# A change to a kernel

A Trainium2 kernel in raw Bass. Each change is traced through the code before it is run; then its result is given, and at the end why.

## The inputs

From the reference program:

~~~python
D_MODEL = 1024
BATCH = 1
SEQ = 256
DEPTH = 2
HEAD_DIM = 64
ROPE_THETA = 10000.0
EPS = 1e-6
Q_BLOCK = 128
A_HEADS = 4
MOBA_BLOCK = 256
MOBA_TOPK = 3
B_HEADS = 8
B_KV_HEADS = 2
WINDOW = 128
C_HEADS = 4
C_HALF = HEAD_DIM // 2
N_BRANCH = 3
D_FF = 2816
CONV_W = 3
A_W = A_HEADS * HEAD_DIM
B_QW = B_HEADS * HEAD_DIM
B_KVW = B_KV_HEADS * HEAD_DIM
C_W = C_HEADS * HEAD_DIM
IN_SIZES = (A_W, A_W, A_W, B_QW, B_KVW, B_KVW, C_W, C_W, C_W, N_BRANCH * D_MODEL)
IN_COLS = sum(IN_SIZES)
SPLIT_POINTS = tuple(np.cumsum(IN_SIZES)[:-1].tolist())
RWKV_HEADS = 8
RWKV_HEAD_DIM = 64
RWKV_WIDTH = RWKV_HEADS * RWKV_HEAD_DIM
DECAY_LORA = 64
AAA_LORA = 64
GATE_LORA = 128
RWKV_GN_EPS = 64e-5
RWKV_COLS = 3 * RWKV_WIDTH + DECAY_LORA + AAA_LORA + GATE_LORA
CONF_WIDTH = 256
CONF_CONV_WIDTH = 31
CONF_COLS = 2 * CONF_WIDTH
SHORT_WIDTH = 256
SHORT_CONV_WIDTH = 3
SHORT_COLS = 3 * SHORT_WIDTH
N_BRANCHES = 3
GATE_COLS = N_BRANCHES * D_MODEL
N_EXPERTS = 8
TOP_K = 2
def setup_inputs(seed=0):
    out = dict(first_inputs(seed))
    for name, value in second_inputs(seed + 1).items():
        if name != "x":
            out[name + "_2"] = value
    return out
def setup_inputs(seed=0):
    import zlib
    import numpy as np
    out = dict(_drawn_inputs(seed))
    spreads = {}
    factors = {'qn_a': 7.883,
     'kn_a': 8.0,
     'qn_b': 8.0,
     'kn_b': 8.0,
     'sinks': 7.046,
     'qn_c': 3.396,
     'kn_c': 3.256,
     'subln': 3.274,
     'conv_b': 4.725,
     'rwkv_w2_2': 8.0,
     'rwkv_a0_2': 5.546,
     'rwkv_k_k_2': 43.535,
     'rwkv_k_a_2': 7.489,
     'rwkv_ln_g_2': 30.483,
     'rwkv_ln_b_2': 29.517,
     'conf_dw_b_2': 5.206,
     'conf_ln_g_2': 21.696,
     'conf_ln_b_2': 23.408}
    for name, (base, spread) in spreads.items():
        noise = np.random.default_rng([zlib.crc32(name.encode()), seed]).standard_normal(out[name].shape)
        drawn = base * np.exp(spread * noise) if base else spread * noise
        out[name] = __import__('jax').numpy.asarray(drawn.astype(out[name].dtype))
    for name, factor in factors.items():
        out[name] = (out[name] * factor).astype(out[name].dtype)
    return out
~~~

## The kernel

This version passes the check below. Parts that the changes do not touch are left out, as marked.

~~~python
from contextlib import ExitStack
import numpy as np
import concourse.bass as bass
from concourse import mybir
F32 = mybir.dt.float32
F32R = mybir.dt.float32r
ALU = mybir.AluOpType
ACT = mybir.ActivationFunctionType
AX = mybir.AxisListType
P = 128
SEQ = 256
TB = SEQ // P
D = 1024
KT = D // P
DEPTH = 2
FF = 2816
FJ = FF // 256
# ... lines 18 to 20 left out
HD = 64
N_QK = 13
CHUNK = 64
KAPPA = float(np.exp(-0.5))
# ... lines 25 to 31 left out
N_PROJ = 4
N_OUT = 4
LAYER1 = N_IN1 + N_PROJ + N_OUT + 3 * FJ
# ... lines 35 to 37 left out
MIX2_0 = DEPTH * LAYER1
FFN_0 = MIX2_0 + MIX2
# ... lines 40 to 74 left out
def homes():
    aside = {}
    for l in range(DEPTH):
        for n in range(2):
            aside[l * LAYER1 + N_IN1 + n] = RING + n
            aside[(MIX2_0, MIX2_1)[l] + N_IN2 + N_PROJ + n] = RING + n
    out = []
    for u in range(MOE_0):
        out.append(aside.get(u, sum(v not in aside for v in range(u)) % RING))
# ... lines 84 to 94 left out
def param_names():
    n = Names()
    for l in range(DEPTH):
        for name, w in (("attn_norm", 8), ("mlp_norm", 8), ("q_gain", N_QK), ("subln", 1), ("sinks", 8), ("lam", 128),
                        ("conv_w", 3 * 44), ("conv_b", 44)):
            n.add(f"{name}{l}", w)
        for name, w in (("mu", 14), ("w0", 4), ("a0", 4), ("k_k", 4), ("k_a", 4), ("r_k", 4), ("conf_dw", 62),
                        ("conf_b", 2), ("conf_g", 2), ("conf_lb", 2), ("short_dw", 6), ("lora", 512), ("g2", 512)):
            n.add(f"{name}{l}", w)
    n.add("router", KT * N_EXP)
# ... lines 105 to 111 stand in the diff
    return n
PAR = param_names()
CST = const_names()
class Steps:
    def __init__(self, sem, known, where):
        self.sem, self.known, self.where = sem, known, where
        self.now, self.steps, self.kind, self.start = 0, {}, "once", 0
    def done(self, *key):
        key = self._named(key)
        self.now += 1
        self.steps[key] = (self.kind, self.now - self.start)
        return self.sem, 1
    def _value(self, kind, n, lag=0):
        if kind == "once":
            return n
        base, per = self.known.get("base", 1), self.known.get("per", 1)
        if kind == "turn":
            return self.where["turn"] * per + (base - lag * per + n)
        return self.where["turns"] * per + (base + n)
    def _named(self, key):
        return (*key, "last turn") if self.where.get("last") else key
    def of(self, *key):
        last = self._named(key)
        key = last if last in self.steps or last in self.known else key
        return self.sem, self._value(*(self.steps.get(key) or self.known.get(key, ("once", 1))))
# ... lines 137 to 143 left out
        self.kind, self.start = "turn", self.now
        self.steps["base"] = self.now
    def again(self):
        self.steps["per"] = self.now - self.start
        self.now = self.start
    def leave(self):
        self.kind, self.start = "after", self.now
        self.where["turn"], self.where["last"] = self.where["turns"], True
def emit(nc, known, stream, par_d, cst_d, rows_d, x_d, out_d, n_stages):
    turn_rows_d = nc.dram_tensor("turn_rows", (SEQ, D), F32).ap()
    ctx = ExitStack()
    with ctx:
        def sb(name, width):
            return ctx.enter_context(nc.sbuf_tensor(name, [P, -(-width // 8) * 8], F32))[:, 0:width]
        where = {"turn": None, "turns": None, "last": False}
        def steps(name):
            return Steps(ctx.enter_context(nc.semaphore(name)), known.get(name, {}), where)
# ... lines 161 to 175 left out
        Z = sb("Z", 21504)
# ... lines 177 to 200 left out
        banks = [ctx.enter_context(nc.psum_tensor(f"bank{i}", [P, 512], F32))[:, :] for i in range(8)]
# ... lines 202 to 204 left out
        def ct(name, i=0, n=None):
            a, w = CST.at[name]
            return cst[:, a + i:a + (w if n is None else i + n)]
        small_at = {}
        def sm(name, width):
            if name not in small_at:
                used = sum(w for _, w in small_at.values())
                assert used + width <= 512
# ... lines 213 to 218 stand in the diff
        G = steps("pool_done")
        s_head = ctx.enter_context(nc.semaphore("head_loaded"))
        s_const = ctx.enter_context(nc.semaphore("const_loaded"))
        s_par = ctx.enter_context(nc.semaphore("par_loaded"))
        s_x = [ctx.enter_context(nc.semaphore(f"x{tb}_loaded")) for tb in range(TB)]
        s_norm_rows = ctx.enter_context(nc.semaphore("norm_rows_loaded"))
        s_group_rows = ctx.enter_context(nc.semaphore("group_rows_loaded"))
        s_out = ctx.enter_context(nc.semaphore("out_stored"))
        s_rows_kept = ctx.enter_context(nc.semaphore("rows_kept"))
        s_rows_asked = ctx.enter_context(nc.semaphore("rows_asked"))
        s_gathered = ctx.enter_context(nc.semaphore("rows_gathered"))
        s_slot = [ctx.enter_context(nc.semaphore(f"slot{i}_loaded")) for i in range(RING + 2)]
        s_moe_slot = [ctx.enter_context(nc.semaphore(f"moe_slot{i}_loaded")) for i in range(MOE_RING)]
        block = ctx.enter_context(nc.Block())
# ... lines 233 to 256 left out
        def cols3(i):
            return slice(i * P, (i + 1) * P)
        QK_TILES = {0: 0, 1: 1, 2: 2, 3: 3, 6: 4, 7: 5, 8: 6, 9: 7, 10: 8, 12: 9, 13: 10, 14: 11, 15: 12}
        QK_PAIRS = [(0, 2), (2, 2), (4, 2), (6, 2), (8, 1), (9, 2), (11, 2)]
# ... lines 261 to 266 left out
        for h in range(4):
            for c in range(2):
                JOBS.append((f"c{c}", h, 6 + h // 2, 64 * (h % 2), 9 + h // 2, 11 + h // 2, 64 * (h % 2) + 32 * c, 32,
                             384 + h * 64))
        PAIRS = [(JOBS[2 * t], JOBS[2 * t + 1]) for t in range(len(JOBS) // 2)]
        N_PAIRS = len(PAIRS)
        PAIR_UNIT = [0, 1, 3, 4, 5, 6, 7]
# ... lines 274 to 279 stand in the diff
            return 4 * c if c < 9 else 36 + 8 * (c - 9)
        def norm_cols(i):
            c, m = QK_PAIRS[i]
            return slice(norm_at(c), norm_at(c) + m * TB * tile_heads(c))
        def attention_schedule():
            out, step_at = [], [2 * k for k in STEP_IN]
            def step(half):
                if half not in step_at:
                    return
                t = step_at.index(half)
# ... lines 290 to 299 left out
            for k in range(N_IN1):
                if k - 3 in PAIR_UNIT and QK_PAIRS[PAIR_UNIT.index(k - 3)][0] in KEY_TILES:
                    out.append(("spread", PAIR_UNIT.index(k - 3)))
                out.append(("half", 2 * k))
                if k - 2 in PAIR_UNIT:
                    out.append(("rotate", PAIR_UNIT.index(k - 2)))
                    out.append(("sumsq", PAIR_UNIT.index(k - 2)))
# ... lines 307 to 341 left out
        qk = Z[:, 0:N_QK * SEQ]
# ... lines 343 to 346 left out
        rot = Z[:, o + 2048:o + 3072].rearrange("p (b n) -> p b n", b=2)
# ... lines 348 to 350 left out
        cs = rot[:, 0, :]
# ... lines 352 to 380 left out
        row_at = ctx.enter_context(nc.sbuf_tensor("row_at", [P, 8], mybir.dt.uint32))[:, 0:1]
        turn_cells = ctx.enter_context(nc.sbuf_tensor("turn_cells", [1, 2 + MORE], mybir.dt.int32))[:, :]
# ... lines 383 to 397 left out
        BR, BA, KR, KA = (slice(64 * i, 64 * i + 64) for i in range(4))
# ... lines 399 to 414 left out
        def halves(v):
            return v.rearrange("p (b n) -> p b n", n=SEQ)
        def grow(v, shape, axis):
            return v.unsqueeze(axis).broadcast_to(shape)
        def load_turns(eng):
            eng.wait_ge(*V.of("turns"))
            where["turns"] = eng.value_load(turn_cells[0:1, 0:1], min_val=N_EXP - 1, max_val=N_EXP - 1 + MORE)
        @block.sync
        def _(sp):
            x_rows, out_rows = (d.rearrange("(b p) n -> p b n", p=P) for d in (x_d, out_d))
            sp.dma_start(xr[:, 0, :], x_rows[:, 0, :]).then_inc(s_x[0], 16)
            sizes = [(par, par_d, PAR.at["attn_norm0"][1], PAR.at["mu0"][0], s_par),
                     (cst, cst_d, CST.at["ident"][1], CST.at["chunk"][0], s_const)]
            for to, src, w, _, _ in sizes:
                sp.dma_start(to[:, 0:w], src[:, 0:w]).then_inc(s_head, 16)
# ... lines 430 to 435 stand in the diff
                    split = any(f <= user < f + FFN for f in ffn_starts)
                    sp.wait_ge(*(V.of("lo", user) if split else T.of("unit", user)))
# ... lines 438 to 443 stand in the diff
                        sp.dma_start(to[:, w:x], src[:, w:x]).then_inc(sem, 16)
                if u == N_IN1:
                    for to, src, w, x, sem in sizes:
                        sp.dma_start(to[:, x:], src[:, x:]).then_inc(sem, 16)
            if n_stages == 4:
                def load(i, expert):
                    sp.dma_start(moe_slot(i), stream[expert * FFN + (MOE_0 + i)]).then_inc(s_moe_slot[MOE_SLOT.at[i]], 16)
# ... lines 451 to 455 left out
                def turn(n, peeled, expert, next_expert):
                    where["turn"] = n
                    for i in range(2, FFN + 2):
                        user = MOE_SLOT.last_user(i)
                        if user >= 2:
                            sp.wait_ge(*V.of("moe_lo", user))
                        elif peeled:
                            sp.wait_ge(*(V.of("first_lo", user) if user >= 0 else first_free(i)))
                        else:
                            sp.wait_ge(*V.before("moe_lo", user % FFN))
# ... lines 466 to 469 left out
                def further(n):
                    return sp.value_load(turn_cells[0:1, bass.ds(n - (N_EXP - 1), 1)], min_val=0, max_val=N_EXP - 1)
                for i in range(2):
                    sp.wait_ge(*first_free(i))
                    load(i, 0)
                turn(0, True, 0, 1)
                with sp.Fori(1, N_EXP - 1) as n:
                    turn(n, False, n, n + 1)
                load_turns(sp)
                turn(N_EXP - 1, False, N_EXP - 1, sp.value_load(turn_cells[0:1, 1:2], min_val=0, max_val=N_EXP - 1))
                with sp.If(N_EXP - 1 < where["turns"]):
                    with sp.Fori(N_EXP, where["turns"] + 1) as n:
                        turn(n, False, further(n), further(n + 1))
                where["last"] = True
            for tb in range(TB):
                sp.wait_ge(*(V.of("x2", 1, tb) if n_stages == 4 else V.of("final")))
                sp.dma_start(out_rows[:, tb, :], xr[:, tb, :]).then_inc(s_out, 16)
            if n_stages >= 3:
                sp.wait_ge(*G.of("final"))
            sp.wait_ge(s_out, 32)
        @block.tensor
        def _(pe):
            where["last"] = False
            mm = nc.tensor.matmul
            def turn_block(src, tag, l, tb, ready, free=None):
                pe.wait_ge(*ready)
                for k in range(KT):
# ... lines 497 to 499 left out
                    t = nc.tensor.transpose(turn_bank(k)[:, at:at + P], src[:, tb, k * P:(k + 1) * P], ct("ident"))
# ... lines 501 to 519 left out
            def turn_first(tag, l):
                pe.wait_ge(*A.of("first_tokens", tag, l))
                for c in range(2):
                    for tb in range(TB):
                        r = nc.tensor.transpose(banks[2][:, c * SEQ + tb * P:c * SEQ + (tb + 1) * P],
                                                first_tokens[:, tb * SEQ + c * P:tb * SEQ + (c + 1) * P], ct("ident"))
# ... lines 526 to 532 left out
            def features_split(bank, w, x, halves=(0, 1)):
                for c in halves:
                    for k in range(KT):
                        at = slice(k * 256 + c * P, k * 256 + (c + 1) * P)
# ... lines 537 to 568 left out
            def project(l, blk, splits, u0, last_ready, bank_free=None, last_turned=None):
# ... lines 570 to 573 left out
                for n, (c, b) in enumerate(BRANCHES[blk]):
# ... lines 575 to 577 left out
                    elif bank_free:
# ... lines 579 to 596 left out
            def project_out(l, blk, u0):
# ... lines 598 to 600 left out
                for n, c, tb, half in steps:
# ... lines 602 to 612 left out
                    elif (n, c) == (3, 1):
                        r.then_inc(*T.done("rows", blk, l, tb, half))
                T.same(("rows", blk, l, 1, 1), ("unit", u))
            def block1(l):
                u0 = l * LAYER1
# ... lines 618 to 636 left out
                for kind, n in SCHED:
                    if kind == "half":
                        half(n // 2, n % 2)
                    elif kind == "sumsq":
                        c, m = QK_PAIRS[n]
                        if l == 0 and n == 0:
                            pe.wait_ge(s_const, 16)
                        pe.wait_ge(*A.of("square", l, c + m - 1))
                        if n >= 1:
                            pe.wait_ge(*A.of("qrms", l, n - 1))
                        for j in range(c, c + m):
                            for tb in range(TB):
                                at = norm_at(j) + tb * tile_heads(j)
                                r = mm(banks[6][:, at:at + tile_heads(j)], squares[:, j * SEQ + tb * P:j * SEQ + (tb + 1) * P],
                                       ct("ones64")[:, 0:P:HD] if c < 9 else ct("ones32")[:, 0:P:32], start=True, stop=True)
                        r.then_inc(*T.done("sumsq", l, n))
# ... lines 653 to 666 stand in the diff
                            r = nc.tensor.transpose(banks[3][:, tb * P:(tb + 1) * P], vb_rows[:, tb * P:(tb + 1) * P], ct("ident"))
                        r.then_inc(*T.done("vb", l))
                    elif kind == "score":
                        pe.wait_ge(*G.of("roped", l, PAIR_OF[PAIRS[n][0][4]]))
                        pe.wait_ge(*V.of("key_normed", l, PAIR_OF[PAIRS[n][0][5]]))
                        if n:
                            pe.wait_ge(*V.of("masked", l, n - 1 if n < 3 else n - 2))
                        if n >= 3 and br_pairs(n - 3):
                            pe.wait_ge(*A.of("probT", l, n - 3))
                        if n == 3:
                            pe.wait_ge(*A.of("qrms", l, len(QK_PAIRS) - 1))
                            pe.wait_ge(*V.of("key_normed", l, len(QK_PAIRS) - 1))
                        for late in range(2):
                            for bank, (br, h, ot, ob, qt, kt, base, kk_, vc) in zip(score_banks(n), PAIRS[n]):
                                q = qk[base:base + kk_, qt * SEQ:(qt + 1) * SEQ]
                                k = qk[base:base + kk_, kt * SEQ:(kt + 1) * SEQ]
# ... lines 683 to 686 left out
                    elif kind == "turn":
# ... lines 688 to 690 left out
                        for j in ((0, 1) if br_pairs(n) else (1,)):
                            for i in range(3):
                                at = 3 * j + i if br_pairs(n) else i
                                r = nc.tensor.transpose(banks[2][:, at * P:(at + 1) * P] if at < 4 else turned_late(n, at - 4),
                                                        prob[:, (n + 1) % 3, j, cols3(i)], ct("ident"))
                        r.then_inc(*T.done("turnp", l, n))
                    elif kind == "value" and values_in(n):
# ... lines 698 to 709 left out
                for i in range(2):
# ... lines 711 to 713 left out
                    r = mm(banks[0][:, i * SEQ:(i + 1) * SEQ], ct("ones64"), cs[:, i * SEQ:(i + 1) * SEQ],
# ... lines 715 to 723 left out
                for (kind, j), n in FFN_UNIT.items():
# ... lines 725 to 732 left out
                        if j >= 2:
                            pe.wait_ge(*V.of("conv", kind, l, j - 2))
                        r = features_split(banks[4 + 2 * (j % 2) + (kind == "up")], *ffn_parts(n))
                    r.then_inc(*T.done("unit", u))
                    T.same((kind, l, j), ("unit", u))
                    if n == 1:
# ... lines 739 to 751 stand in the diff
                    u = FFN_0 + n
                    if n == 0:
                        continue
                    pe.wait_ge(*V.of("lo", u))
                    if kind == "down":
                        pe.wait_ge(*V.of("dense_hidden", j))
# ... lines 758 to 768 left out
            def rwkv(l, fill, conformer):
                tc = nc.tensor
                def heads_and_chunks(hs):
                    return [(h, slice(64 * c, 64 * c + 64)) for h in hs for c in range(2)]
# ... lines 773 to 783 left out
                for i in range(2):
                    mm(banks[i], ct("ones64"), flat(t3)[:, i * 512:(i + 1) * 512], start=True, stop=True)\
# ... lines 786 to 788 left out
                for x, src, ready in ((2, v_, V.of("shift", l, 5)), (0, b_, V.of("bn", l)), (1, k_, V.of("kt", l))):
                    pe.wait_ge(*ready)
                    for tb in range(TB):
                        if n >= 2:
                            pe.wait_ge(*A.of("tm", l, n - 2))
                        elif n == 0:
                            pe.wait_ge(*V.of("kkms", l))
                        for t in range(4):
                            r = tc.transpose(banks[2 + n % 2][:, t * P:(t + 1) * P], src[:, t, tb * P:(tb + 1) * P],
                                             ct("ident"))
# ... lines 799 to 802 left out
                for tb in range(TB):
                    for t in range(4):
                        r = mm(banks[0][:, tb * 8 + 2 * t:tb * 8 + 2 * t + 2], t0[:, t, tb * P:(tb + 1) * P],
                               ct("heads2"), start=True, stop=True)
# ... lines 807 to 811 left out
                for p in range(TB):
# ... lines 813 to 816 left out
                    def quarters():
                        for c in range(2):
                            for odd in range(2):
                                yield c, odd, slice(64 * c, 64 * c + 64), slice(64 * odd, 64 * odd + 64)
# ... lines 821 to 838 left out
                    for lv in range(5):
                        inner, outer = level_fill(p, lv)
                        for g in range(2):
                            hs = range(4 * g, 4 * g + 4)
                            if lv == 0:
                                pe.wait_ge(*G.of("tri1", l, p, g))
# ... lines 845 to 847 left out
                            pe.wait_ge(*G.of("off", l, p, lv, g))
# ... lines 849 to 853 left out
                        for g in range(2):
                            hs = range(4 * g, 4 * g + 4)
                            pe.wait_ge(*(V.of("inv", l, p, lv - 1, g) if lv else G.of("first", l, p, g)))
# ... lines 857 to 983 left out
            if n_stages == 4:
# ... lines 985 to 990 left out
                mm(three[:, 2, :], ct("ones"), sel[:, 1, 0:8], start=False, stop=True).then_inc(*T.done("places"))
# ... lines 992 to 1004 left out
                def turn(n, peeled, last=False):
# ... lines 1006 to 1019 left out
                    def turn_hidden(j):
# ... lines 1021 to 1023 left out
                        for c in range(2):
                            r = nc.tensor.transpose(banks[6][:, c * P:(c + 1) * P], hid_m[:, j % 2, c * P:(c + 1) * P],
                                                    ct("ident"))
                            if c == 0 and peeled and j in SCATTER:
                                r.then_inc(*T.done("scattered", SCATTER.index(j)))
# ... lines 1029 to 1068 left out
                                r = nc.tensor.transpose(banks[7][:, tb * P:(tb + 1) * P], pickw[:, tb, :], ct("ident"))
# ... lines 1070 to 1099 left out
        def _(sc):
# ... lines 1101 to 1157 left out
            def block1(l):
# ... lines 1159 to 1188 left out
                def unit(n):
# ... lines 1190 to 1198 left out
                    elif n == 5:
                        act_(qk[:, 8 * SEQ:9 * SEQ], bank[:, 0:SEQ], ACT.Copy, scale=pr(f"q_gain{l}", 8)).then_inc(*A.done("q8", l))
                        act_(squares[:, 8 * SEQ:9 * SEQ], bank[:, 0:SEQ], ACT.Square).then_inc(*A.done("square", l, 8))
                        act_(vb_rows, bank[:, SEQ:2 * SEQ], ACT.Copy).then_inc(*A.done("in1", l, n))
                    elif n < 9:
                        c = QK_TILES[2 * n]
                        act_(squares[:, c * SEQ:(c + 2) * SEQ], bank, ACT.Square).then_inc(*A.done("square", l, c + 1))
# ... lines 1206 to 1211 left out
                for kind, n in SCHED:
# ... lines 1213 to 1219 left out
                    if kind == "sumsq":
                        c, m = QK_PAIRS[n]
                        sc.wait_ge(*T.of("sumsq", l, n))
                        dim = HD if c < 9 else 32
# ... lines 1224 to 1252 left out
                    elif kind == "turn":
# ... lines 1254 to 1256 left out
                        to = probTs[turned_to(n)]
                        if br_pairs(n):
                            act_(to[:, 0:512], banks[2], ACT.Copy).then_inc(*A.done("probT", l, n))
# ... lines 1260 to 1262 left out
                        else:
                            act_(to[:, (n % 2) * 384:(n % 2 + 1) * 384], banks[2][:, 0:384], ACT.Copy).then_inc(*A.done("probT", l, n))
# ... lines 1265 to 1329 left out
            def mixer(l, u0):
# ... lines 1331 to 1393 left out
                sc.wait_ge(*G.of("cumex", l))
# ... lines 1395 to 1463 left out
            if n_stages == 4:
# ... lines 1465 to 1477 left out
                def turn(n, peeled, last=False):
# ... lines 1479 to 1487 left out
                    for half in range(2):
                        if peeled:
                            act_(y_hi[:, half:half + 1], ct("ones", 0, 1), ACT.Copy).then_inc(*A.done("y", half))
# ... lines 1491 to 1539 left out
        def _(ve):
# ... lines 1541 to 1610 left out
            def rms_apply(tag, l, tb):
                ve.wait_ge(*G.of("rstd", tag, l, tb))
# ... lines 1613 to 1661 left out
            def block1(l):
                u0 = l * LAYER1
# ... lines 1664 to 1675 left out
                def quarter(n, q, hi, ready):
                    at = slice(q * 512, (q + 1) * 512)
# ... lines 1678 to 1698 left out
                lam_init = 0.8 - 0.6 * float(np.exp(-0.3 * l))
# ... lines 1700 to 1716 left out
                def qk_norm(i):
                    ve.wait_ge(*A.of("qrms", l, i))
                    v.reciprocal(norms[:, norm_cols(i)], norms[:, norm_cols(i)]).then_inc(*V.done("qrstd", l, i))
                    c, m = QK_PAIRS[i]
                    if c in KEY_TILES:
# ... lines 1722 to 1724 left out
                                      grow(norms[:, norm_cols(i)], [P, n, m * SEQ // n], 2)).then_inc(*V.done("wide_norms", l, i))
                def key_norm(i):
                    c, m = QK_PAIRS[i]
                    k = qk[:, c * SEQ:(c + m) * SEQ]
                    ve.wait_ge(*T.of("spread", l, i))
                    ve.wait_ge(*G.of("roped", l, i))
                    v.tensor_tensor(k, k, banks[7][:, 0:m * SEQ], ALU.mult).then_inc(*V.done("key_normed", l, i))
# ... lines 1732 to 1741 stand in the diff
                    if kind == "half" and n % 2 == 0 and n:
                        split(n // 2 + 1)
                    if kind == "sumsq":
                        qk_norm(n)
                    if kind == "spread":
                        key_norm(n)
                    if kind == "vb":
                        lambda_sums()
                    if kind == "rotate":
# ... lines 1751 to 1758 left out
                    blocks = (slice(0, 128), slice(128, 384))
                    if kind == "score":
                        mask = ct("window" if br == "b" else "causal")
# ... lines 1762 to 1781 left out
                    elif kind == "norm":
# ... lines 1783 to 1826 left out
                def second_split(i):
                    if i:
                        for q in ((0, 1) if i == 4 else (i + 1,) if i < 3 else ()):
                            at = slice(q * 512, (q + 1) * 512)
# ... lines 1831 to 1863 left out
            def layer_norm(tag, l, out_key, ready, add, lo=None):
# ... lines 1865 to 1883 left out
                def scale(tb):
                    ve.wait_ge(*G.of("lnrstd", tag, l, tb))
# ... lines 1886 to 1918 left out
            def mixer(l, u0):
# ... lines 1920 to 1986 left out
                ve.wait_ge(*G.of("cumex", l))
# ... lines 1988 to 2043 left out
                def group_norm_end(tb):
                    o, og = rwo[:, tb, :], heads_of(rwo, tb)
                    ve.wait_ge(*G.of("grstd", l, tb))
# ... lines 2047 to 2075 left out
                for p in range(TB):
                    for pair in range(2):
                        for odd in range(2):
# ... lines 2079 to 2082 left out
                            v.tensor_tensor(gram[:, at:at + 2, :].rearrange("p h (w n) -> p (h w) n", w=2),
                                            banks[2 * pair + odd].rearrange("p (q n) -> p q n", q=4),
                                            grow(ct("chunk"), [P, 4, P], 1), ALU.mult).then_inc(*V.done("gram", l, p, pair, odd))
                    for g in range(2):
# ... lines 2087 to 2089 left out
                        v.tensor_tensor(tri[:, 4 * g:4 * g + 4, :], banks[g][:, 0:256].rearrange("p (h n) -> p h n", h=4),
                                        grow(ct("first"), [P, 4, 64], 1), ALU.mult).then_inc(*V.done("first", l, p, g))
# ... lines 2092 to 2171 left out
            if n_stages == 4:
# ... lines 2173 to 2246 left out
                v.tensor_tensor(which, mine, grow(ct("slots", 0, 8), [P, MORE, 8], 1), ALU.mult).then_inc(*V.done("which"))
# ... lines 2248 to 2261 left out
                def y_low(half, key):
                    at = slice(half * 512, (half + 1) * 512)
                    v.scalar_tensor_tensor(out=y_lo[:, at], in0=banks[half], scalar=sm("slot_weight", 1),
                                           in1=y_hi[:, at].bitcast(F32), op0=ALU.mult, op1=ALU.subtract).then_inc(*key)
                def turn(n, peeled, last=False):
                    where["turn"] = n
# ... lines 2268 to 2280 left out
                    for i in range(2, FFN + 2):
                        at = i % FFN
                        if i == 4:
                            for half in range(2):
                                ve.wait_ge(*A.of("y", half))
                                if peeled:
                                    v.tensor_copy(y_lo[:, half:half + 1], ct("ones", 0, 1)).then_inc(*V.done("y", half))
# ... lines 2288 to 2294 left out
                        if kind == "far":
# ... lines 2296 to 2298 left out
                            elif not peeled:
# ... lines 2300 to 2302 left out
                        if kind == "far" and j:
                            hT(j - 1)
                            if j - 1 in SCATTER:
                                accumulate(SCATTER.index(j - 1))
# ... lines 2307 to 2328 left out
                with ve.Fori(1, where["turns"]) as n:
                    turn(n, False)
                V.leave()
                turn(where["turns"], False, True)
# ... lines 2333 to 2346 left out
        def _(po):
            where["last"] = False
            g = nc.gpsimd
            def own():
                po.wait_ge(*G.last())
# ... lines 2352 to 2354 left out
            def rms(tag, l):
                for tb in range(TB):
                    po.wait_ge(*V.of("rms", tag, l, tb))
                    power(sm("rstd", 2)[:, tb:tb + 1], sm("ms", 2)[:, tb:tb + 1], G.done("rstd", tag, l, tb))
            def block1(l):
                rms("b1", l)
                def roped(i):
# ... lines 2362 to 2368 stand in the diff
                    g.tensor_tensor(q, q, rot[:, i % 2, 0:w], ALU.add).then_inc(*G.done("roped", l, i))
                for i in range(len(QK_PAIRS)):
                    roped(i)
                if l == 0:
                    load_norm_rows(0, 0)
                    load_group_rows(0)
                rms("f1", l)
            def ln(tag, l, key):
                for tb in range(TB):
                    po.wait_ge(*V.of("lnvar", tag, l, tb))
                    power(sm("rstd", 2)[:, tb:tb + 1], sm("ms", 2)[:, tb:tb + 1], G.done("lnrstd", tag, l, tb))
                po.wait_ge(*V.of(key, l, TB - 1))
# ... lines 2381 to 2386 left out
            def mixer(l, u0):
                def group_rstd(tb):
                    po.wait_ge(*V.of("gms", l, tb))
                    var = sm("gvar", 16)[:, 8 * tb:8 * tb + 8]
                    power(var, var, G.done("grstd", l, tb))
                def masked(p, lv, gg):
                    hs = slice(4 * gg, 4 * gg + 4)
                    g.tensor_tensor(off[:, hs, :], gram[:, hs, BA], grow(ct("levels", lv * 64, 64), [P, 4, 64], 1), ALU.mult)\
                        .then_inc(*G.done("off", l, p, lv, gg))
                if l == 0:
                    po.wait_ge(s_par, 32)
                    po.wait_ge(s_const, 32)
                po.wait_ge(*V.of("cum", l))
                g.tensor_tensor(flat(t2), flat(t1), flat(t0), ALU.subtract).then_inc(*G.done("cumex", l))
                for p in range(TB):
                    for gg in range(2):
                        hs = slice(4 * gg, 4 * gg + 4)
                        po.wait_ge(*V.of("first", l, p, gg))
                        po.wait_ge(*V.of("gram", l, p, 1, gg))
                        if p:
                            po.wait_ge(*T.of("o", l, 1))
                        else:
                            po.wait_ge(*V.of("bonus", l))
                            po.wait_ge(*V.of("ends", l))
                        ident4 = grow(ct("unit"), [P, 4, 64], 1)
                        g.tensor_tensor(tri[:, hs, :], tri[:, hs, :], ident4, ALU.add).then_inc(*G.done("tri1", l, p, gg))
                        masked(p, 0, gg)
                        inv = invs[0]
                        g.tensor_tensor(inv[:, hs, :], gram[:, hs, BA], grow(ct("near"), [P, 4, 64], 1), ALU.mult)\
                            .then_inc(*G.done("inv1", l, p, gg))
                        own()
                        g.tensor_tensor(inv[:, hs, :], inv[:, hs, :], ident4, ALU.add).then_inc(*G.done("first", l, p, gg))
                    for lv in range(5):
                        for gg in range(2):
                            if lv:
                                po.wait_ge(*T.of("lev", l, p, lv - 1, gg))
# ... lines 2423 to 2428 left out
            g.memset(mh, -0.5).then_inc(*G.done("minus_half"))
# ... lines 2430 to 2432 left out
            if n_stages >= 3:
                mixer(0, MIX2_0)
                po.wait_ge(*V.of("gb", 0))
                load_group_rows(1)
                ln("ln2", 0, "x2")
            if n_stages == 4:
# ... lines 2439 to 2442 left out
                po.wait_ge(s_rows_kept, 16 * TB)
                def turn(n):
                    where["turn"] = n
                    po.wait_ge(*V.of("row_at"))
# ... lines 2447 to 2450 left out
                load_turns(po)
                with po.Fori(1, where["turns"]) as n:
                    turn(n)
                where["turn"], where["last"] = where["turns"], True
                ln("ln2", 1, "x2")
            G.steps[("final",)] = (G.kind, G.now - G.start)
    return {"matmul_done": T.steps, "scalar_done": A.steps, "vector_done": V.steps, "pool_done": G.steps}
def constants():
    f = np.float32
    c = {}
    i, j = np.meshgrid(np.arange(P), np.arange(P), indexing="ij")
    c["ident"] = (i == j).astype(f)
    c["ones64"] = (i // 64 == j // 64).astype(f)
    c["ones32"] = (i // 32 == j // 32).astype(f)
# ... lines 2465 to 2481 stand in the diff
    same = i // CHUNK == j // CHUNK
    strict, upto = (same & (i < j)).astype(f), (same & (i <= j)).astype(f)
    c["chunk"] = np.concatenate([upto[:, 0:64] + upto[:, 64:128], strict[:, 0:64] + strict[:, 64:128]], 1)
    c["earlier"] = (i < j).astype(f)
    c["slots"] = j.astype(f)
    c["ones"] = np.ones((P, P), f)
    def level(n, lo, hi):
        return ((lo // (2 * n) == hi // (2 * n)) & (lo % (2 * n) < n) & (hi % (2 * n) >= n)).astype(f)
# ... lines 2490 to 2492 left out
    c["levels"] = np.concatenate([narrow(level(n, i, j)) for n in (2, 4, 8, 16, 32)], 1)
    c["unit"] = narrow((i == j).astype(f))
    c["heads2"] = (i[:, 0:2] // 64 == j[:, 0:2]).astype(f)
    c["reset"] = np.tile((np.arange(SEQ) % CHUNK != 0).astype(f), (P, 1))
    e, g = np.meshgrid(np.arange(8), np.arange(8), indexing="ij")
    c["token"] = (i + P * j)[:, 0:TB].astype(f)
    c["tie"] = np.tile((g < e).astype(f).reshape(1, 64), (P, 1))
    return pack(CST, c)
def pack(names, arrays):
    out = np.zeros((P, names.size), np.float32)
# ... lines 2503 to 2509 left out
def paired_units(gate, up):
    pair = np.concatenate([u.reshape(KT, P, -1, 256).transpose(2, 1, 0, 3) for u in (gate, up)], 3)
# ... lines 2512 to 2515 left out
def lay_out(x):
    stream, par = np.empty((N_UNITS, P, UNIT), np.float32), {}
# ... lines 2518 to 2523 left out
        for kind, j in ffn_order():
# ... lines 2525 to 2527 left out
        for kind, j in moe_order():
            put(down[j:j + 1] if kind == "down" else pair[j, int(kind == "far")][None])
    for l in range(DEPTH):
        w = np.array(x["w_in"][l])
# ... lines 2532 to 2540 left out
        two = lambda n: np.tile(x[n][l], 2).reshape(P, 1)
        four = lambda n: np.tile(x[n][l], 4).reshape(P, 1)
        par[f"q_gain{l}"] = np.concatenate([two("qn_a")] * 2 + [two("kn_a")] * 2 + [two("qn_b")] * 4 + [two("kn_b")]
                                           + [four("qn_c")] * 2 + [four("kn_c")] * 2, 1)
        par[f"subln{l}"] = two("subln")
        par[f"sinks{l}"] = np.tile(x["sinks"][l].reshape(1, 8), (P, 1))
        lam = np.concatenate([x[n][l] for n in ("lam_q1", "lam_k1", "lam_q2", "lam_k2")])
        par[f"lam{l}"] = np.tile(lam.reshape(1, 128), (P, 1))
        par[f"conv_w{l}"] = x["conv_w"][l].reshape(3, 44, P).transpose(2, 0, 1).reshape(P, 132)
        par[f"conv_b{l}"] = columns(x["conv_b"][l])
    for l in range(DEPTH):
# ... lines 2552 to 2565 left out
        par[f"lora{l}"] = np.concatenate([x["rwkv_w2_2"][l], x["rwkv_a2_2"][l]], 0)
# ... lines 2567 to 2569 left out
    rows = np.stack([np.concatenate([x[n][l] for n in ("ln1_g_2", "ln1_b_2", "ln2_g_2", "ln2_b_2", "rwkv_ln_g_2",
# ... lines 2571 to 2573 left out
def kernel(**inputs):
    import concourse.bacc as _bacc
    from concourse.bass_utils import run_bass_kernel_spmd as _run
    arrays = lay_out({n: np.asarray(a) for n, a in inputs.items()})
# ... lines 2578 to 2587 left out
~~~

## The check

Each version is built for the chip and then run in the instruction-level simulator with its race detector on. The run must end, and the outputs must be finite and agree with the reference within bounds. A version can fail by a data race, a semaphore race, a deadlock, NaN or inf, wrong values, a read of memory that it has not written, or a refusal by the build. The simulator fills memory that was never written with NaN and refuses most reads of bytes that still belong to an earlier tile.

## Change 1, to the kernel above

~~~diff
--- before.py
+++ after.py
@@ -105,7 +105,7 @@
     return n
 def const_names():
     n = Names()
-    for name, w in (("ident", 128), ("ones64", 128), ("ones32", 128), ("rot64", 128), ("rot32", 128), ("mean256", 128),
+    for name, w in (("ident", 128), ("ones64", 128), ("ones32", 128), ("mean256", 128),
                     ("causal", 384), ("window", 384), ("cos64", 256), ("sin64", 256), ("cos32", 256), ("sin32", 256),
                     ("chunk", 128), ("earlier", 128), ("slots", 128), ("ones", 128), ("first", 64), ("near", 64), ("levels", 5 * 64), ("unit", 64), ("heads2", 2), ("reset", 256), ("tie", 64), ("token", TB)):
         n.add(name, w)
@@ -213,6 +213,7 @@
                 small_at[name] = (used, width)
             a, w = small_at[name]
             return small[:, a:a + w]
+        s_halves = [ctx.enter_context(nc.semaphore(f"halves_swapped{b}")) for b in range(2)]
         T = steps("matmul_done")
         A = steps("scalar_done")
         V = steps("vector_done")
@@ -274,6 +275,15 @@
         PAIR_OF = {c + j: i for i, (c, m) in enumerate(QK_PAIRS) for j in range(m)}
         VB_AT, STEP_IN = 7, (6, 8, 9, 10, 11, 12, 13, 14, 15, 16, 17, 18, 19)
         KEY_TILES = (2, 3, 8, 11, 12)
+        SWAP_AFTER = 5
+        def half_rows(i):
+            half = 32 if QK_PAIRS[i][0] < 9 else 16
+            return [(slice(a, a + half), slice(a ^ half, (a ^ half) + half)) for a in range(0, P, half)]
+        def halves_swapped(l, i):
+            per = [len(half_rows(n)) if n % 2 == i % 2 else 0 for n in range(len(QK_PAIRS))]
+            return s_halves[i % 2], 16 * (l * sum(per) + sum(per[:i + 1]))
+        def pair_copied(l, i):
+            return A.of("square", l, 8) if QK_PAIRS[i][0] == 8 else A.of("in1", l, PAIR_UNIT[i])
         def tile_heads(c):
             return 2 if c < 9 else 4
         def norm_at(c):
@@ -430,6 +440,13 @@
             sp.dma_start(xr[:, 1, :], x_rows[:, 1, :]).then_inc(s_x[1], 16)
             n_main = {1: LAYER1, 2: 2 * LAYER1, 3: FFN_0 + FFN, 4: MOE_0}[n_stages]
             ffn_starts = [l * LAYER1 + N_IN1 + N_PROJ + N_OUT for l in range(DEPTH)] + [FFN_0]
+            def swap_halves(l, i):
+                c, m = QK_PAIRS[i]
+                sp.wait_ge(*pair_copied(l, i))
+                if i >= 2:
+                    sp.wait_ge(*G.of("roped", l, i - 2))
+                for to, of in half_rows(i):
+                    sp.dma_start(rot[to, i % 2, 0:m * SEQ], qk[of, c * SEQ:(c + m) * SEQ]).then_inc(s_halves[i % 2], 16)
             for u in range(n_main):
                 if HOME[u] in HOME[:u]:
                     user = max(w for w in range(u) if HOME[w] == HOME[u])
@@ -438,6 +455,8 @@
                 if HOME[u] >= RING:
                     l = u // LAYER1 if u < MIX2_0 else int(u >= MIX2_1)
                     sp.wait_ge(*(T.of("sumsq", l, len(QK_PAIRS) - 1) if u < MIX2_0 else T.of("o", l, 3)))
+                if u < MIX2_0 and u % LAYER1 - SWAP_AFTER in PAIR_UNIT:
+                    swap_halves(u // LAYER1, PAIR_UNIT.index(u % LAYER1 - SWAP_AFTER))
                 sp.dma_start(slot(u), stream[u]).then_inc(s_slot[HOME[u]], 16)
                 if u == 2:
                     for to, src, w, x, sem in sizes:
@@ -653,14 +672,13 @@
                     elif kind == "spread":
                         c, m = QK_PAIRS[n]
                         pe.wait_ge(*V.of("wide_norms", l, n))
-                        pe.wait_ge(*V.of("rotsin", l, n))
+                        if n > 1:
+                            pe.wait_ge(*V.of("key_normed", l, 1 if n == 4 else 4))
                         for j in range(m):
                             for tb in range(TB):
                                 at = slice(j * SEQ + tb * P, j * SEQ + (tb + 1) * P)
                                 r = nc.tensor.transpose(banks[7][:, at], wide_norms[:, at], ct("ident"))
                         r.then_inc(*T.done("spread", l, n))
-                    elif kind == "rotate":
-                        rotate(l, n)
                     elif kind == "vb":
                         pe.wait_ge(*A.of("in1", l, 5))
                         for tb in range(TB):
@@ -739,13 +757,6 @@
                         turn_first("f1", l)
                         T.same(("gate", l, 0), ("first", "f1", l))
                 T.same(("rows", "f1", l, 1, 1), ("unit", u))
-            def rotate(l, i):
-                c, m = QK_PAIRS[i]
-                pe.wait_ge(*A.of("square", l, c + m - 1) if c == 8 else A.of("in1", l, PAIR_UNIT[i]))
-                if i >= 1:
-                    pe.wait_ge(*V.of("key_normed" if QK_PAIRS[i - 1][0] in KEY_TILES else "rotsin", l, i - 1))
-                mm(banks[7][:, 0:m * SEQ], ct("rot64" if c < 9 else "rot32"), qk[:, c * SEQ:(c + m) * SEQ],
-                   start=True, stop=True).then_inc(*T.done("rotated", l, i))
             def swiglu():
                 first_unit(xr, "f2", 0, [V.of("x1", 0, tb) for tb in range(TB)], V.of("lnres", "ln1", 0, 1), FFN_0, *ffn_parts(0), KT)
                 for (kind, j), n in FFN_UNIT.items():
@@ -1732,10 +1743,8 @@
                 def qk_rot(i):
                     c, m = QK_PAIRS[i]
                     w, dim = m * SEQ, "64" if c < 9 else "32"
-                    ve.wait_ge(*T.of("rotated", l, i))
-                    if i >= 2:
-                        ve.wait_ge(*G.of("roped", l, i - 2))
-                    v.tensor_tensor(halves(rot[:, i % 2, 0:w]), halves(banks[7][:, 0:w]),
+                    ve.wait_ge(*halves_swapped(l, i))
+                    v.tensor_tensor(halves(rot[:, i % 2, 0:w]), halves(rot[:, i % 2, 0:w]),
                                     grow(ct("sin" + dim), [P, m, SEQ], 1), ALU.mult)\
                         .then_inc(*V.done("rotsin", l, i))
                 for kind, n in SCHED:
@@ -2362,7 +2371,7 @@
                     c, m = QK_PAIRS[i]
                     w, dim = m * SEQ, "64" if c < 9 else "32"
                     q = qk[:, c * SEQ:(c + m) * SEQ]
-                    po.wait_ge(*T.of("rotated", l, i))
+                    po.wait_ge(*halves_swapped(l, i))
                     g.tensor_tensor(halves(q), halves(q), grow(ct("cos" + dim), [P, m, SEQ], 1), ALU.mult).then_inc(*G.done("cosq", l, i))
                     own()
                     po.wait_ge(*V.of("rotsin", l, i))
@@ -2465,17 +2474,11 @@
     c["mean256"] = np.full((P, P), 1.0 / 256, f)
     for dim in (64, 32):
         half = dim // 2
-        rot = np.zeros((P, P), f)
-        for m in range(P):
-            if m % dim < half:
-                rot[m + half, m] = -1.0
-            else:
-                rot[m - half, m] = 1.0
-        c[f"rot{dim}"] = rot
+        sign = np.where(np.arange(P) % dim < half, -1.0, 1.0).astype(f)[:, None]
         inv = (f(1.0) / np.power(f(10000.0), np.arange(0, dim, 2, dtype=f) / f(dim))).astype(f)
         ang = np.arange(SEQ, dtype=f)[None, :] * inv[np.arange(P) % half][:, None]
         c[f"cos{dim}"] = np.cos(ang).astype(f)
-        c[f"sin{dim}"] = np.sin(ang).astype(f)
+        c[f"sin{dim}"] = sign * np.sin(ang).astype(f)
     causal = np.where(j <= i, 0.0, -BIG).astype(f)
     c["causal"] = np.concatenate([causal, np.zeros((P, P), f), causal], 1)
     c["window"] = np.concatenate([causal, np.where(j > i, 0.0, -BIG).astype(f), causal], 1)
~~~

### Trace

1. The hunks, in order.
- `const_names`: `rot64` and `rot32` go, 256 columns less.
- Two semaphores `halves_swapped0/1` are added.
- Helpers `half_rows`, `halves_swapped`, `pair_copied`, and `SWAP_AFTER = 5`.
- SP gains `swap_halves`: SBUF to SBUF DMAs from `qk` into `rot[:, i % 2]`, called in the load loop before the stream DMA.
- PE: `spread` loses its `rotsin` wait and gains a `key_normed` wait; the `rotate` matmul into bank 7 goes.
- V: `qk_rot` works in place on `rot`, waits on the new semaphore and drops the `roped` wait.
- G: `roped` waits on the new semaphore in place of `rotated`.
- Constants: the sign moves into `sin`.

2. Do the values agree? The old matrix gave row m the value -q[m+half] for m % dim < half, otherwise q[m-half]. `half_rows` for dim 64 yields a = 0, 32, 64, 96 from 32, 0, 96, 64. For dim 32 there are eight slices of 16: 0 from 16, 16 from 0, up to 112 from 96. Thus row m receives its partner, and `sign * np.sin(ang)` supplies -1 in the lower half. `sign` is [128,1] and broadcasts over 256 columns. The product equals the old one.

3. Semaphore counts. Pairs 0 to 4 start at c = 0, 2, 4, 6, 8 and have 4 DMAs each; pairs 5 and 6 have 8 each. Even parity: pairs 0, 2, 4, 6 give 4, 8, 12, 20, so waits of 64, 128, 192, 320. Odd parity: 4, 8, 16, so 64, 128, 256. Layer 1 starts from 320 and 256: pair 0 waits for 384 and pair 6 for 640. Every DMA adds 16, so each wait is the complete sum of everything issued on that semaphore so far. The Trainium skill says that an intermediate count does not tell which bytes have landed when DMAs share a semaphore; here no partial count is used.

4. Can later increments meet an earlier wait? Pair i+2 uses the same semaphore, but SP first does `sp.wait_ge(*G.of("roped", l, i - 2))`. `roped` of i follows G's own wait and `rotsin` of i, which follows V's wait. Both waiters have passed before the next increments. At the layer boundary pairs 0 and 1 omit this wait, but `A.of("in1", 1, 0)` comes only after layer 0's attention, which waited for `roped` of the query pairs and `key_normed` of the key pairs. That closes it.

5. `rot` and `qk` hazards. V's in-place read follows the full DMA count. G's `cosq` overwrites `qk` only after the same count, so the DMAs have read their source. The next DMA into the same half of `rot` follows `roped`, the last reader. `pair_copied` names `square 8` for tile 8, after `q8` on the strict FIFO ScalarE, and `in1` elsewhere: the same events the old PE read used. `cs = rot[:, 0, :]` is used late in attention, after pair 6; layer 1's swap 0 follows `in1(1,0)`. Other aliases of that part of `Z` lie in lines left out.

6. Operands: each DMA moves 16 or 32 partitions by 256 or 512 fp32, with the same dtype and shape on both sides and partitions only in dim 0. It is issued from SP and neither casts nor transposes. V's two inputs are SBUF and start at partition 0. These are legal.

7. Does SP deadlock? Swap i is at u = PAIR_UNIT[i] + 5: u = 5, 6, 8, 9, 10, 11, 12. Pair 0 at u = 5 waits for unit 0's copy, whose stream was issued at u = 0. V reaches `rotate 0` at k = 2, having asked for `split(3)`, already issued. For pair 6, u = 12 waits for `roped 4`; V reaches that at k = 7 and has split unit 8, already issued. The ring wait precedes the swap and asks for unit u - RING; PE no longer stops at `rotate`, so it advances. RING itself is left out, but a ring of three or more asks PE for nothing beyond V's position. No cycle is found.

8. Bank 7. `spread` runs for pairs 1, 4 and 6. Pair 4 waits for `key_normed 1`, pair 6 for `key_normed 4`: the previous readers. Pair 1 has no previous pair; it waits for `wide_norms 1`, later on V than any reader of the former layer. The score at n == 3 keeps its `key_normed` wait for pair 6. `wide_norms` is rewritten only after `key_norm`, which waited for `spread`. Bank 7 is ordered.

9. Which waits left with `rotate`? At layer 0, pair 0, V reads `sin64` and G reads `cos64`, written by the DMA signalling `s_const`, issued at u == 2. G's `block1` is entirely printed and has no `s_const` wait; it formerly relied on `T.of("rotated")`. Is `s_const` still known there? For pair 0, `swap_halves` waits only for `A.of("in1", 0, 0)`. PE's printed `s_const` wait stands in `sumsq` 0.

10. The printed schedule appends `rotate` before `sumsq` for the same pair. The old matmul therefore read `rot64` ahead of that printed wait, with `A.of("in1", 0, 0)` as its only printed predecessor. Since the version before passes, the constants were ordered by something earlier: either ScalarE's path to `in1`, or lines of PE or V that are left out. If through `in1`, SP's wait inherits it and both table reads stay covered. If through PE's hidden lines, `in1` need not carry it to the `cosq` read. The deciding lines are left out. In time, the constant DMA is issued three units before the swaps, although issue order on a queue is not completion order.

11. Names and offsets: `CST.at["chunk"][0]` moves down with the table, and the split loads follow it; `pack` uses names. No printed line still reads `rot64`, `rot32` or `rotated`. SBUF use shrinks.

12. Values, counts, reuse of `rot`, bank 7 and SP's progress all close. The riskiest access is G's and V's first read of the cos and sin tables, whose order may rest on `pair_copied` carrying what the old `rotate` had before it; its printed predecessor was the same `in1` event, and SP keeps that wait. A data race there is the remaining possibility. The forecast is a pass, with limited confidence.

Verdict before the run: it passes the check (chance of passing: 60 in 100).

### Result

The version passed the check. It also gave the right result on a Trainium2 chip.

## Why change 1 passed

A near version failed with a semaphore race:

~~~text
SemaphoreRace: DVE (I-17060) waits for semaphore $100 halves_swapped >= 64, which can be met by SP (I-93) (incremented it to 16), SP (I-94) (incremented it to 32), SP (I-95) (incremented it to 48), SP (I-96) (incremented it to 64) and also by SP (I-94) (incremented it to 32), SP (I-95) (incremented it to 48), SP (I-96) (incremented it to 64), SP (I-100) (incremented it to 80): on hardware the wait may pass after either.
~~~

From that version to this one:

~~~diff
--- before.py
+++ after.py
@@ -214,5 +214,5 @@
             a, w = small_at[name]
             return small[:, a:a + w]
-        s_halves = ctx.enter_context(nc.semaphore("halves_swapped"))
+        s_halves = [ctx.enter_context(nc.semaphore(f"halves_swapped{b}")) for b in range(2)]
         T = steps("matmul_done")
         A = steps("scalar_done")
@@ -281,6 +281,6 @@
             return [(slice(a, a + half), slice(a ^ half, (a ^ half) + half)) for a in range(0, P, half)]
         def halves_swapped(l, i):
-            per = [len(half_rows(n)) for n in range(len(QK_PAIRS))]
-            return s_halves, 16 * (l * sum(per) + sum(per[:i + 1]))
+            per = [len(half_rows(n)) if n % 2 == i % 2 else 0 for n in range(len(QK_PAIRS))]
+            return s_halves[i % 2], 16 * (l * sum(per) + sum(per[:i + 1]))
         def pair_copied(l, i):
             return A.of("square", l, 8) if QK_PAIRS[i][0] == 8 else A.of("in1", l, PAIR_UNIT[i])
@@ -447,5 +447,5 @@
                     sp.wait_ge(*G.of("roped", l, i - 2))
                 for to, of in half_rows(i):
-                    sp.dma_start(rot[to, i % 2, 0:m * SEQ], qk[of, c * SEQ:(c + m) * SEQ]).then_inc(s_halves, 16)
+                    sp.dma_start(rot[to, i % 2, 0:m * SEQ], qk[of, c * SEQ:(c + m) * SEQ]).then_inc(s_halves[i % 2], 16)
             for u in range(n_main):
                 if HOME[u] in HOME[:u]:
~~~

The version holds because no two swaps in flight share a semaphore. The place where it could most easily have broken is the count that `qk_rot` and `roped` await. Each swap is four or eight independent DMAs adding 16 each. The Trainium skill says that two DMAs in flight on one semaphore can fill each other's count, and asks for one semaphore per in-flight slot.

The near version had one `halves_swapped`. Pair 0's wait was for 64, met by I-93 to I-96. Pair 1 is issued without a `roped` wait, since `if i >= 2` skips it, so I-100 could replace I-93 in the count: the message lists I-94, I-95, I-96 and I-100 for the same wait. DVE could then read `rot` before all of pair 0 had landed.

Here `s_halves[i % 2]` puts pairs 0 and 1 on different semaphores, and `per` counts only pairs of one parity. The next user of a semaphore, pair i + 2, passes `sp.wait_ge(*G.of("roped", l, i - 2))` first. `roped` of a pair follows G's own wait and, through `rotsin`, V's wait. So every wait equals the total issued so far: 64, 128, 192, 320 for even pairs and 64, 128, 256 for odd ones in layer 0.

The trace in hindsight. The forecast was right. Steps 3 and 4 decided it: the totals per parity, and `roped` of pair i standing between both waiters and the increments of pair i + 2. The near version had the same `roped` wait; what it lacked, and what its message reports, is the separate semaphore and total for each parity.

Step 7 rested on the unprinted `RING`, step 8 partly on unprinted readers of bank 7, and steps 9 and 10 on the unprinted event that orders the constants load before the first `sin64` and `cos64` reads. The passing run settles all three for the checker: no deadlock, no race on bank 7, and no race on the tables. Which unprinted line covers the tables remains unknown.

To carry over. When one engine's matmul is replaced by several DMAs that signal a semaphore, check that each awaited count is the total of all groups on that semaphore up to its own, and that the next group's increments are ordered after both waits or after the increments that those waits count.
